# A change to a kernel

A Trainium2 kernel in raw Bass. Each change is traced through the code before it is run; then its result is given, and at the end why.

## The inputs

From the reference program:

~~~python
D_MODEL = 1024
BATCH = 1
SEQ = 512
DEPTH = 2
CHUNK = 64
Q_BLOCK = 128
PLE_DIM = 256
EPS = 1e-6
NEG_INF = -1e30
SGU_WIDTH = 512
SGU_GROUPS = 4
SGU_GROUP_DIM = SGU_WIDTH // SGU_GROUPS
SGU_BLOCK = 128
POOL_WINDOWS = (2, 4, 8, 16)
POOL_WIDTH = 512
POOL_GROUPS = len(POOL_WINDOWS)
POOL_GROUP_DIM = POOL_WIDTH // POOL_GROUPS
MLA_HEADS = 4
MLA_NOPE = 128
MLA_ROPE = 64
MLA_QK = MLA_NOPE + MLA_ROPE
MLA_V = 128
MLA_WIDTH = MLA_HEADS * MLA_V
MLA_Q_RANK = 256
MLA_KV_RANK = 128
ROPE_THETA = 10000.0
SB_HEADS = 4
SB_HEAD_DIM = 128
SB_WIDTH = SB_HEADS * SB_HEAD_DIM
N_BRANCH = 4
IN_SIZES = (SGU_WIDTH, SGU_WIDTH, SGU_WIDTH,
            POOL_WIDTH, POOL_WIDTH,
            MLA_Q_RANK, MLA_KV_RANK, MLA_ROPE, MLA_WIDTH,
            SB_WIDTH, SB_WIDTH, SB_WIDTH, SB_WIDTH,
            N_BRANCH * D_MODEL)
N_IN = sum(IN_SIZES)
kernel_name = 'hybrid_gated_parallel_streaming_block'
~~~

The reference program's inputs, by name, type and shape:

~~~text
x: float32 [1, 512, 1024]
p: float32 [2, 1, 512, 256]
positions: int32 [1, 512]
norm_g: float32 [2, 1024]
w_in: float32 [2, 1024, 9664]
ln_v_g: float32 [2, 512]
ln_v_b: float32 [2, 512]
sgu_w: float32 [2, 4, 128, 128]
sgu_b: float32 [2, 4, 128]
w_a_out: float32 [2, 512, 1024]
pool_w: float32 [2, 4, 128, 128]
pool_scale: float32 [2, 512]
w_b_out: float32 [2, 512, 1024]
cq_norm_g: float32 [2, 256]
w_uq: float32 [2, 256, 768]
ckv_norm_g: float32 [2, 128]
w_ukv: float32 [2, 128, 1024]
q_norm_g: float32 [2, 192]
k_norm_g: float32 [2, 192]
w_c_out: float32 [2, 512, 1024]
w_d_out: float32 [2, 512, 1024]
w_o: float32 [2, 1024, 1024]
w_ple: float32 [2, 256, 1024]
ple_norm_g: float32 [2, 1024]
w_ple_gate: float32 [2, 1024, 1024]
~~~

## The kernel

This version passes the check below. Parts that the changes do not touch are left out, as marked.

~~~python
from contextlib import ExitStack
import numpy as np
import concourse.bass as bass
from concourse import mybir
F32 = mybir.dt.float32
F32R = mybir.dt.float32r
BF16 = mybir.dt.bfloat16
I32 = mybir.dt.int32
U16 = mybir.dt.uint16
ALU = mybir.AluOpType
ACT = mybir.ActivationFunctionType
AXIS_X = mybir.AxisListType.X
P = 128
D_MODEL, SEQ, DEPTH = 1024, 512, 2
KD = D_MODEL // P
TB = SEQ // P
G = 4
PLE = 256
ROPE = 64
HALF = ROPE // 2
QK = P + ROPE
EPS = 1e-6
NEG = -1e30
# ... lines 24 to 28 left out
PAIR = 2
# ... lines 30 to 66 left out
CC, CONSTS = columns(("ident", P), ("ones", P), ("negtri", P), ("neg_i", P), ("mask_c", P), ("mask_d", P),
                     ("keep", 1), ("inv_edge", G * PAD), ("inv_win", G), ("freq", 1))
SM, SMALL = columns(("eps_v", TB), ("root", TB), ("r", TB), ("lat_sum", 2 * TB), ("lat_root", 2 * TB),
                    ("lat_inv", 2 * TB), ("bn", 6 * TB), ("mv", 2 * TB), ("ln_root", TB), ("ln_inv", TB),
# ... lines 71 to 82 stand in the diff
PIECES = ((0, 512), (512, 1024), (1024, TRI))
GROUPS = ((3,), (2, 0), (1,))
TWO_PI = (6.28125, 0.0019350051879882812, 3.019916050561733e-07)
PI_IN = 3.1415925
ROUND = 12582912.0
def after(n):
    assert n >= 0
    return n + 1
# ... lines 91 to 96 left out
def build(nc, x_in, p_in, pos_in, w_in, par_in, rows_in, const_in, out):
    ctx = ExitStack()
    with ctx:
        def sb(name, shape, dt=F32):
            return ctx.enter_context(nc.sbuf_tensor(name, shape, dt))
# ... lines 102 to 104 left out
        WIDE = G * SEQ
# ... lines 106 to 111 left out
        ident = sb("ident", [P, P])
# ... lines 113 to 132 left out
        def plan(start, stop, *items):
            made, o = [], int(start * K)
            for name, shape, dt in items:
                made.append(at(name, o, [P, *shape], dt))
                o += -(-int(np.prod(shape)) * 4 // 32) * 32
            assert o <= stop * K <= ARENA, (items, o)
            return made
        act_hi = at("act_hi", 0, [P, 2 * WIDE], F32R, act_at)
        act_lo = at("act_lo", 2 * WIDE * 4, [P, 2 * WIDE], F32R, act_at)
# ... lines 142 to 158 left out
        lo_1, hi_0, lo_0 = plan(58, 64, *[(n, [SEQ], F32R) for n in ("pool_lo1", "pool_hi0", "pool_lo0")])
        pool_hi, pool_lo = (hi_0, hi_1, hi_2, hi_3), (lo_0, lo_1, lo_2, lo_3)
        (krr,) = plan(83, 84, ("krr", [TB, 2, HALF], F32))
        pos_i, pos_f, freq = plan(22, 23, ("pos_i", [TB], I32), ("pos_f", [TB], F32), ("freq", [G + 1], F32))
        ang, turns, freq_b = plan(22.5, 24, ("ang", [TB, HALF], F32), ("turns", [TB, HALF], F32), ("freq_b", [P], F32))
        (freq_row,) = plan(21.5, 22, ("freq_row", [HALF], F32))
# ... lines 165 to 184 stand in the diff
        dq_hi, dq_lo, dk_hi, dk_lo, z_s, sp, s_hi, s_lo = plan(
            40, 72, *[(n, [SEQ], F32R) for n in ("dq_hi", "dq_lo", "dk_hi", "dk_lo")],
            ("z_s", [TRI], F32), ("sp", [TRI], F32), ("s_hi", [SLOTS * P], F32R), ("s_lo", [SLOTS * P], F32R))
        sz_a, sz_d = plan(81, 85, *[(n, [SEQ], F32) for n in ("sz_a", "sz_d")])
        s_half, s_turned = plan(48, 53, ("s_half", [TRI], F32)) + plan(72, 77, ("s_turned", [TRI], F32))
# ... lines 190 to 199 left out
        ps = ctx.enter_context(nc.psum_tensor("ps", [P, 8 * 512], F32))
        def bank(b, n=512):
            return ps[:, b * 512:b * 512 + n]
        def banks(b, n, width):
            return ps[:, b * 512:(b + n) * 512].rearrange("p (b c) -> p b c", b=n)[:, :, 0:width]
        def sem(name):
            return ctx.enter_context(nc.semaphore(name))
        def sems(names):
            return [sem(n) for n in names.split()]
        landed = [sem(f"landed{d}") for d in range(KD)]
        pos_loaded, par_loaded, const_loaded, rows_loaded, p_loaded, out_stored = sems(
            "pos_loaded par_loaded const_loaded rows_loaded p_loaded out_stored")
        first_hi_made, first_lo_made, last_half = sems("first_hi_made first_lo_made last_half")
        raw_loaded = [sem(f"raw_loaded{s}") for s in range(RING)]
        slot_done = [sem(f"slot_done{s}") for s in range(RING)]
        w_hi_made, w_lo_made, mix_lo_made, mix_hi_kept = sems("w_hi_made w_lo_made mix_lo_made mix_hi_kept")
        dve_step, act_step = sems("dve_step act_step")
        ones_made, consts_made, rope_args, rope_sines, freq_made, freq_ready, freq_taken = sems(
            "ones_made consts_made rope_args rope_sines freq_made freq_ready freq_taken")
        hx_hi_made, hx_made, n_squared, n_summed, n_split, n_total, n_root = sems(
            "hx_hi_made hx_made n_squared n_summed n_split n_total n_root")
        gain_diag, gain_ready, gain_taken, h_scaled, h_hi_made, h_made = sems(
            "gain_diag gain_ready gain_taken h_scaled h_hi_made h_made")
        lat_squared, lat_var, lat_root, lat_scaled, lat_taken, lat_ready, lat_hi_made, lat_made = sems(
            "lat_squared lat_var lat_root lat_scaled lat_taken lat_ready lat_hi_made lat_made")
        ln_var, ln_root, ln_taken, vn_hi_made, ln_made, wsum_ready, off_made = sems(
            "ln_var ln_root ln_taken vn_hi_made ln_made wsum_ready off_made")
        bx_copied, trail_made, v_ready, v_hi_made, v_made = sems("bx_copied trail_made v_ready v_hi_made v_made")
        pool_hi_made, pool_made, p_ready, pooled, bz_tanh, b_made, b_hi_made, act_b_made = sems(
            "pool_hi_made pool_made p_ready pooled bz_tanh b_made b_hi_made act_b_made")
        mix_ready, mix_taken, krr_made = sems("mix_ready mix_taken krr_made")
# ... lines 231 to 238 stand in the diff
            "z_ready z_masked z_log past_made a_exp a_halved a_merged a_made a_split od_ready od_gated od_hi_made act_d_made")
        az_tanh, az_taken, a_gated, a_hi_made, act_a_made, dz_tanh, dz_taken = sems(
            "az_tanh az_taken a_gated a_hi_made act_a_made dz_tanh dz_taken")
        g_tanh, y_ready, y_taken, m_done = sems("g_tanh y_ready y_taken m_done")
        x_moved, ple_hx_made, o_squared, o_summed, o_split, o_total, o_root, o_inv, p_split = sems(
            "x_moved ple_hx_made o_squared o_summed o_split o_total o_root o_inv p_split")
        e_ready, e_taken, gate_scaled, gate_tanh, x_made = sems("e_ready e_taken gate_scaled gate_tanh x_made")
# ... lines 246 to 249 left out
        def sm(name, i=None, n=1):
            s = SM[name]
            return small[:, s] if i is None else small[:, s.start + i:s.start + i + n]
# ... lines 253 to 262 left out
        def by_tile(t, a, b):
            return t[:, a:b].bitcast(U16).rearrange("p (t c u) -> p t u c", c=P, u=2)
        def plane_tiles(t, a, b):
            return t[:, a:b].bitcast(U16).rearrange("p (t u c) -> p t u c", u=2, c=P)
        def slot(q, k=0):
            return (3 * q + k) * P
        def queries_of(t, kb):
# ... lines 270 to 276 stand in the diff
        def tile(t, i, n=SEQ):
            return t[:, i * n:(i + 1) * n]
# ... lines 279 to 336 left out
        def _(sync):
# ... lines 338 to 343 left out
            def turn(lp, first):
                for b in range(first, first + 3):
                    sync.wait_ge(t_split, after(lp * 6 + b))
# ... lines 347 to 354 stand in the diff
            def load_x(d):
                sync.dma_start(tile(x, d), x_in[:, d * SEQ:(d + 1) * SEQ]).then_inc(landed[d], 16)
# ... lines 357 to 373 left out
            for l in range(DEPTH):
                for name in ORDER:
# ... lines 376 to 381 left out
                    if name == "wo0":
                        sync.wait_ge(act_a_made, after(l * G + G - 1))
# ... lines 384 to 389 stand in the diff
                    if l or not (name.startswith("lat") or name == "av0"):
                        load(l, name)
# ... lines 392 to 431 left out
        def _(pe):
# ... lines 433 to 436 left out
            def mm3(o, a_hi, a_lo, b_hi, b_lo, first=True, last=True, skip=False):
                pe.matmul(o, a_hi, b_hi, start=first, stop=False, skip_group_check=skip)
                pe.matmul(o, a_hi, b_lo, start=False, stop=False, skip_group_check=skip)
                return pe.matmul(o, a_lo, b_hi, start=False, stop=last, skip_group_check=skip)
            def project(l, name, b):
                w_hi, w_lo = chunk(l, name)
                for k in range(KD):
                    last = mm3(bank(b), w_hi[:, k, :], w_lo[:, k, :], tile(h_hi, k), tile(h_lo, k), k == 0,
                               k == KD - 1)
                last.then_inc(done(l, name), 1)
            def project_rows(l, name, i, hi, lo, b, n=SEQ, rope_frequencies=False, taken=None):
# ... lines 448 to 450 left out
                for u in range(2):
                    k = 2 * i + u
                    if rope_frequencies and u:
                        pe.wait_ge(freq_made, after(0))
                        pe.wait_ge(lat_taken, after(0))
                        pe.transpose(ps[:, FREQ_AT:FREQ_AT + P], freq_b[:], ident[:]).then_inc(freq_ready, 1)
# ... lines 457 to 467 left out
            def first_rows(c):
# ... lines 469 to 471 left out
                for u in range(2):
                    k = 2 * c + u
                    at_ = [slice(k * SEQ + t * P, k * SEQ + (t + 1) * P) for t in range(TB)]
# ... lines 475 to 579 left out
            def gate_b(l, d, b, before, n):
                pe.wait_ge(before, after(n))
                project(l, f"gb{d}", b)
            def branch_b(l, d, b, before, n):
                pe.wait_ge(before, after(n))
                if d % 2 == 0:
                    chunk(l, f"yb{d // 2}")
                s = number(l, f"yb{d // 2}") % RING
                for k in range(G):
                    if d == 0:
                        pe.wait_ge(act_b_made, after(l * G + k))
                    last = mm3(bank(b), w_hi_t[s][:, d % 2 * G + k, :], w_lo_t[s][:, d % 2 * G + k, :],
                               tile(act_hi, k), tile(act_lo, k), k == 0, k == G - 1)
                last.then_inc(done(l, f"yb{d // 2}") if d % 2 else yb_ready, 1)
            def scores(n):
# ... lines 595 to 600 left out
                for b in (3, 2, 0, 1):
                    keys = (b + 1) * P
                    for q, k in ((qr_hi, kr_hi), (qr_hi, kr_lo), (qr_lo, kr_hi)):
                        for h in range(PAIR):
                            s = 3 * h * 512 + ROW_AT[b]
                            at_ = slice(h * ROPE, (h + 1) * ROPE)
                            last = pe.matmul(ps[:, s:s + keys], q[at_, b * P:keys], k[at_, 0:keys], start=False,
# ... lines 608 to 630 stand in the diff
                w_hi, w_lo = chunk(l, f"kq{p}")
                q_hi = w_hi[:].rearrange("p k c -> p (k c)")
                q_lo = w_lo[:].rearrange("p k c -> p (k c)")
                k_at = slice(2 * PAIR * QK, 2 * PAIR * QK + PAIR * P)
# ... lines 635 to 640 stand in the diff
                               t % 2 == 0, True, True)
                last.then_inc(k_ready, 1)
# ... lines 643 to 653 stand in the diff
                                   q_hi[:, c], q_lo[:, c], k == 0, k == 1)
                last.then_inc(done(l, f"kq{p}"), 1)
                if p == 0:
# ... lines 657 to 663 stand in the diff
                gate_b(l, d + 2, 6, gb_tanh, l * KD + d + 1 - p)
                branch_b(l, d + 2, 7, yb_taken, l * KD + d + 1 - p)
                if p:
                    pe.wait_ge(yb_taken, after(l * KD + d + 1))
# ... lines 668 to 682 stand in the diff
                for b in (3, 2, 0, 1):
                    s, keys = ROW_AT[b], (b + 1) * P
                    last = mm3(ps[:, s:s + keys], tile(dq_hi, b, P), tile(dq_lo, b, P), dk_hi[:, 0:keys],
# ... lines 686 to 700 left out
            def branch(l, name, first, hi, lo, at_, b, signal):
                s = number(l, name) % RING
                for k in range(G):
                    c = slice((at_ + k) * SEQ, (at_ + k + 1) * SEQ)
                    last = mm3(bank(b), w_hi_t[s][:, first + k, :], w_lo_t[s][:, first + k, :], hi[:, c], lo[:, c],
                               k == 0, k == G - 1)
# ... lines 707 to 718 stand in the diff
                    n = n0 + head
                    stick_scores(n)
                    pe.wait_ge(dz_taken if head else act_c_made, after(n - 1 if head else n0 + 3))
                    project(l, f"az{head}", 7)
# ... lines 723 to 770 left out
            def tail(l):
                n0 = l * KD
                pe.wait_ge(m_done, after(n0 + 6))
# ... lines 774 to 779 left out
                pe.wait_ge(m_done, after(n0 + 7))
                out_product(l, "wo0", 0, KD - 1, w0).then_inc(done(l, "wo0"), 1)
                out_product(l, "wo1", 1, KD - 1, w1).then_inc(done(l, "wo1"), 1)
                for d in range(2, KD):
                    if d >= 4:
                        pe.wait_ge(x_moved, after(n0 + d - 4))
# ... lines 786 to 830 left out
        def _(act):
            made = [0]
            def weights_up_to(l, name, ahead=0):
                stop = min(number(l, name) + ahead + 1, DEPTH * CHUNKS)
                for c in range(made[0], stop):
                    s, n = c % RING, width(ORDER[c % CHUNKS])
                    act.wait_ge(raw_loaded[s], loaded_at[c])
                    act.activation(w_hi_t[s][:, 0:n, :], w_raw_t[s][:, 0:n, :], ACT.Copy).then_inc(w_hi_made, 1)
                made[0] = max(made[0], stop)
# ... lines 840 to 860 left out
            def front(l):
# ... lines 862 to 923 left out
                def bz(g, b):
                    act.wait_ge(*end_of(l, f"bz{g}"))
                    act.activation(tile(sz_b, g), bank(b), ACT.Tanh, scale=0.5).then_inc(bz_tanh, 1)
# ... lines 927 to 929 left out
                for t in range(TB):
                    act.wait_ge(v_ready, after(l * TB + t))
                    act.activation(by_head(act_hi[:, WIDE:2 * WIDE], t), bank(t).rearrange("p (h c) -> p h c", h=G),
                                   ACT.Copy).then_inc(v_hi_made, 1)
                bz(1, 4)
                weights_up_to(l, "mix")
                for g in reversed(range(G)):
# ... lines 937 to 940 left out
                    act.activation(tile(pooled_t, g), bank(POOL_BANKS[g]), ACT.Copy, scale=sm("pool_gain", g)).then_inc(
                        pooled, 1)
                def b_high(g):
                    act.wait_ge(b_made, after(l * G + g))
                    act.activation(tile(act_hi, g), bank(BZ_BANKS[g]), ACT.Copy).then_inc(b_hi_made, 1)
# ... lines 946 to 961 left out
            def keys_squared(l, p):
                kb = K_BANK[p]
                act.wait_ge(k_ready, after(l * 2 + p))
                for b in range(2):
                    act.activation(k_sq[:, 2 * b:2 * b + 2].rearrange("p t h c -> p (t h c)"), bank(kb + b),
                                   ACT.Square).then_inc(k_squared, 1)
                act.activation(sm("root", 0), eps[:], ACT.Sqrt)
            def keys_root(l, p):
                weights_up_to(l, f"kq{p}", 2)
                act.wait_ge(k_var, after(l * 2 + p))
                act.activation(sm("qk_root", 8, 8), sm("qk_sum", 8, 8), ACT.Sqrt, bias=eps[:], scale=1.0 / QK).then_inc(
                    k_root, 1)
            def queries_squared(l, p):
                weights_up_to(l, f"kq{p}", 3)
                act.wait_ge(*end_of(l, f"kq{p}"))
# ... lines 977 to 979 left out
            def gate_b(l, d, b):
                act.wait_ge(*end_of(l, f"gb{d}"))
                if l or d > 1:
                    act.wait_ge(yb_taken, after(l * KD + d - 2))
                act.activation(th_b[:, d % 2, :], bank(b), ACT.Tanh, scale=0.5).then_inc(gb_tanh, 1)
            def exponentials(n, h):
                sc = 3 * h * 512
                for k, blocks in enumerate(GROUPS):
# ... lines 988 to 1007 stand in the diff
            def pair_c(l, p):
                d, head, n, lp = 4 * p, PAIR * p, l * G + PAIR * p, l * 2 + p
                kq, kb, fill = f"kq{p}", K_BANK[p], 10 - K_BANK[p]
# ... lines 1011 to 1017 stand in the diff
                for t in range(TB):
                    last = act.activation(q_tok[:, :, t, :], bank(t, PAIR * QK).rearrange("p (h c) -> p h c", h=PAIR)[:, :, 0:P],
# ... lines 1020 to 1027 stand in the diff
                act.wait_ge(q_taken, after(lp))
                split(3)
                split(4)
                act.wait_ge(q_rotated, after(lp))
                split(5)
                gate_b(l, d, fill)
                gate_b(l, d + 1, kb)
                def high(b, o, gain):
                    act.activation(o, flat_tok(b), ACT.Copy, scale=col(l, gain) if gain else 1.0).then_inc(t_hi_made, 1)
                for b, (o, gain) in enumerate(((kn_hi[:, 0], "kn"), (kn_hi[:, 1], "kn"), (kr_hi[:], None),
                                               (qn_hi[:, 0], "qn"))):
                    if b == 3:
                        weights_up_to(l, kq, 5)
# ... lines 1041 to 1047 stand in the diff
                weights_up_to(l, kq, 6)
# ... lines 1049 to 1065 stand in the diff
                weights_up_to(l, f"dk{head}", 3)
            def weights_turned(n, u):
                act.wait_ge(a_merged, after(n * 2 + u))
                for q in ((3,), (2, 0, 1))[u]:
                    o, i, m = slot(q), ROW_AT[q], (q + 1) * P
                    act.activation(s_hi[:, o:o + m], sp[:, i:i + m], ACT.Copy).then_inc(a_made, 1)
            def gate(l, name, i, b):
# ... lines 1073 to 1075 left out
                act.activation(th[:, i % 4, :], bank(b), ACT.Tanh, scale=0.5).then_inc(g_tanh, 1)
                weights_up_to(l, name, 3)
            def heads_d(l):
                for i in range(4):
                    act.wait_ge(*end_of(l, f"dv{i}"))
                    if i == 3:
                        for t in range(TB):
# ... lines 1083 to 1088 stand in the diff
                act.wait_ge(*end_of(l, "au0"))
                weights_up_to(l, "au0", 3)
                for head in range(G):
                    n = l * G + head
                    magnitudes, exps = [], []
                    for k, (a, b) in enumerate(PIECES):
                        act.wait_ge(z_masked, after(n * 3 + k))
                        act.activation(z_s[:, a:b], ps[:, a:b], ACT.Abs).then_inc(act_step, 1)
                        magnitudes.append(own.next())
                    for (a, b), k in zip(PIECES, magnitudes):
                        act.wait_ge(act_step, k)
                        act.activation(z_s[:, a:b], z_s[:, a:b], ACT.Exp, scale=-1.0).then_inc(act_step, 1)
# ... lines 1101 to 1107 left out
                    act.activation(sz_a[:], bank(7), ACT.Tanh, scale=0.5).then_inc(az_tanh, 1)
                    weights_up_to(l, f"az{head}", 3)
                    for k, (a, b) in enumerate(PIECES):
                        act.wait_ge(past_made, after(n * 3 + k))
                        act.activation(sp[:, a:b], sp[:, a:b], ACT.Exp).then_inc(a_exp, 1)
                        act.wait_ge(a_exp, after(n * 3 + k))
                        act.activation(plane_tiles(s_half, a, b), by_tile(sp, a, b), ACT.Copy).then_inc(a_halved, 1)
# ... lines 1115 to 1121 left out
                    act.activation(tile(act_hi, head), bank(6), ACT.Copy).then_inc(a_hi_made, 1)
# ... lines 1123 to 1130 left out
                    act.activation(sz_d[:], bank(7), ACT.Tanh, scale=0.5).then_inc(dz_tanh, 1)
# ... lines 1132 to 1136 left out
                    act.activation(tile(d_hi, head), bank(3), ACT.Copy).then_inc(od_hi_made, 1)
# ... lines 1138 to 1154 left out
            def tail(l):
                n0 = l * KD
                for d in range(KD):
                    act.wait_ge(x_moved, after(n0 + d))
                    if l or d > 1:
                        act.wait_ge(o_summed, after(n0 + d - 2))
# ... lines 1161 to 1198 left out
        def _(dve):
# ... lines 1200 to 1203 left out
            def low(o, src, hi_part):
                return dve.tensor_tensor(o, src, hi_part.bitcast(F32), ALU.subtract)
# ... lines 1206 to 1221 left out
                dve.tensor_copy(ident[:], c_st[:, CC["ident"]])
# ... lines 1223 to 1262 left out
            def front(l):
# ... lines 1264 to 1388 left out
                def b_low(g):
                    dve.wait_ge(b_hi_made, after(l * G + g))
                    low(tile(act_lo, g), bank(BZ_BANKS[g]), tile(act_hi, g)).then_inc(act_b_made, 1)
                pool_split(1)
                pool_split(0)
                for t in range(TB):
                    dve.wait_ge(v_hi_made, after(l * TB + t))
                    low(by_head(act_lo[:, WIDE:2 * WIDE], t), bank(t).rearrange("p (h c) -> p h c", h=G),
                        by_head(act_hi[:, WIDE:2 * WIDE], t)).then_inc(v_made, 1)
# ... lines 1398 to 1417 left out
                for g in range(G):
# ... lines 1419 to 1422 left out
                    dve.scalar_tensor_tensor(mix_t[:, g, :].rearrange("p (t s) -> p t s", t=TB),
                                             bank(g).rearrange("p (t s) -> p t s", t=TB), sm("ln_col", g),
                                             over(mix_off[:, g, :], [P, TB, P], 1), ALU.mult, ALU.add).then_inc(
# ... lines 1426 to 1431 left out
            def branch_b(l, d, b):
                dve.wait_ge(gb_tanh, after(l * KD + d))
                if d % 2:
                    dve.wait_ge(*end_of(l, f"yb{d // 2}"))
                else:
                    dve.wait_ge(yb_ready, after(l * (KD // 2) + d // 2))
                dve.scalar_tensor_tensor(merged[:, d, :], th_b[:, d % 2, :], 1.0, bank(b), ALU.add, ALU.mult).then_inc(
                    yb_taken, 1)
            def maxima(n, h):
                sc = 3 * h * 512
                for k, blocks in enumerate(GROUPS):
                    dve.wait_ge(s_ready, after((n - h) * 3 + 2 * k + h))
                    for b in blocks:
                        o = sc + ROW_AT[b] + b * P + P // 2
                        last = dve.memset(ps[0:P // 2, o:o + P // 2], NEG)
                    settle(last)
                    for b in blocks:
                        s = sc + ROW_AT[b]
                        settle(dve.tensor_reduce(sm("top", h * TB + b), ps[:, s:s + (b + 1) * P], AXIS_X, ALU.max))
                        last = dve.tensor_tensor(sm("bias", h * TB + b), sm("top", h * TB + b),
                                                 sm("neg_rq", b * PAIR + h), ALU.mult)
                    last.then_inc(s_max, 1)
            def probabilities(n, h):
                for k, blocks in enumerate(GROUPS):
                    dve.wait_ge(exp_made, after(n * 3 + k))
# ... lines 1457 to 1477 stand in the diff
                lp = l * 2 + p
                dve.wait_ge(k_squared, after(lp * 2 + 1))
                settle(dve.tensor_reduce(sm("qk_sum", 8, 8), k_sq[:].rearrange("p t h c -> p (t h) c"), AXIS_X, ALU.add))
                pairs = [P, TB, PAIR]
                dve.tensor_tensor(sm("qk_sum", 8, 8).rearrange("p (t h) -> p t h", h=PAIR),
                                  sm("qk_sum", 8, 8).rearrange("p (t h) -> p t h", h=PAIR),
                                  over(sm("kr_sum"), pairs, 2), ALU.add).then_inc(k_var, 1)
            def keys_scaled(l, p):
                lp, kb = l * 2 + p, K_BANK[p]
                dve.wait_ge(k_root, after(lp))
# ... lines 1488 to 1498 left out
            def pair_c(l, p):
                d, head, n, lp = 4 * p, PAIR * p, l * G + PAIR * p, l * 2 + p
                kb, fill = K_BANK[p], 10 - K_BANK[p]
# ... lines 1502 to 1512 stand in the diff
                cos = q_cos[:].rearrange("p t a c -> p t (a c)")
                dve.tensor_tensor(q_rot[:].rearrange("p t h a c -> p t h (a c)"), q, over(cos, wide, 2), ALU.mult)
                dve.tensor_tensor(q_swap[:, :, :, 1, :], q[:, :, :, 0:HALF], over(q_sin[:, :, 0, :], half, 2), ALU.mult)
                settle(dve.tensor_tensor(q_swap[:, :, :, 0, :], q[:, :, :, HALF:ROPE], over(q_sin[:, :, 1, :], half, 2),
# ... lines 1517 to 1523 stand in the diff
                                  (kr_lo[:], kr_hi[:], None), (qn_lo[:, 0], qn_hi[:, 0], "qn"),
                                  (qn_lo[:, 1], qn_hi[:, 1], "qn"), (qr_lo[:], qr_hi[:], None))[b]
                    dve.wait_ge(t_hi_made, after(lp * 6 + b))
                    (gained_low(o, flat_tok(b), col(l, gain), h) if gain else low(o, flat_tok(b), h)).then_inc(t_made, 1)
# ... lines 1528 to 1531 left out
                dve.wait_ge(q_root, after(lp))
# ... lines 1533 to 1539 left out
                branch_b(l, d + 1, kb + 1)
                turned_low(3)
                turned_low(4)
                turned_low(5)
# ... lines 1544 to 1571 stand in the diff
                        dv_made, 1)
                query_d(l, 0)
                key_d(l * G)
                for head in range(G):
# ... lines 1576 to 1583 left out
                    for k, (a, b) in enumerate(PIECES):
                        dve.wait_ge(z_log, after(n * 3 + k))
                        settle(dve.scalar_tensor_tensor(sp[:, a:b], ps[:, a:b], 0.0, z_s[:, a:b], ALU.max, ALU.add))
                        for q in GROUPS[k]:
                            back = slice(ROW_AT[q] + (q + 1) * P - 1, ROW_AT[q] - 1 if ROW_AT[q] else None, -1)
# ... lines 1589 to 1591 left out
                        dve.tensor_tensor(sp[:, a:b], ps[:, a:b], past[:, a:b], ALU.subtract).then_inc(past_made, 1)
                    dve.wait_ge(az_tanh, after(n))
                    dve.scalar_tensor_tensor(sz_a[:], sz_a[:], 1.0, bank(7), ALU.add, ALU.mult).then_inc(az_taken, 1)
# ... lines 1595 to 1601 left out
                    low(tile(act_lo, head), bank(6), tile(act_hi, head)).then_inc(act_a_made, 1)
# ... lines 1603 to 1611 left out
                    dve.scalar_tensor_tensor(sz_d[:], sz_d[:], 1.0, bank(7), ALU.add, ALU.mult).then_inc(dz_taken, 1)
# ... lines 1613 to 1616 left out
                    low(tile(d_lo, head), bank(3), tile(d_hi, head)).then_inc(act_d_made, 1)
            def merge(l):
                t0, y0 = l * 3 * KD, l * 3 * (KD // 2)
                def gated(o, i, b):
                    dve.wait_ge(g_tanh, after(t0 + i))
                    dve.scalar_tensor_tensor(o, th[:, i % 4, :], 1.0, bank(b), ALU.add, ALU.mult).then_inc(y_taken, 1)
                    dve.wait_ge(y_taken, after(t0 + i))
                dve.wait_ge(act_d_made, after(l * G + G - 1))
                for i in range(KD // 2):
                    at_ = [MERGE_BANKS[(12 * i + u) % 8] for u in range(12)]
# ... lines 1627 to 1644 left out
            def tail(l):
                n0 = l * KD
# ... lines 1647 to 1750 left out
def constants():
# ... lines 1752 to 1756 left out
    parts = dict(
        ident=(row == col), ones=np.ones((P, P)), negtri=-1.0 * (row >= col), neg_i=NEG * (row == col),
# ... lines 1759 to 1792 left out
~~~

## The check

Each version is built for the chip and then run in the instruction-level simulator with its race detector on. The run must end, and the outputs must be finite and agree with the reference within bounds. A version can fail by a data race, a semaphore race, a deadlock, NaN or inf, wrong values, a read of memory that it has not written, or a refusal by the build. The simulator fills memory that was never written with NaN and refuses most reads of bytes that still belong to an earlier tile.

## Change 1, to the kernel above

~~~diff
--- before.py
+++ after.py
@@ -71,12 +71,12 @@
                     ("kr_sum", TB), ("qk_sum", 16), ("qk_root", 16), ("qk_inv", 16), ("rq", 8), ("neg_rq", 8),
                     ("top", 8), ("bias", 8), ("total", 8), ("inv_total", 8), ("pool_gain", G), ("ln_col", 2 * G))
 ROW_AT = {3: 0, 2: 512, 0: 896, 1: 1024}
-COL_AT = {0: 0, 1: 512, 3: 896, 2: 1024}
 TRI = 1280
-SLOTS = 14
+SLOTS = 13
+TURNS_C = {"kq1": (0, 0), "yb2": (0, 1), "dv0": (1, 0), "dv2": (1, 1)}
 TURNS_D = {"az1": (0, 0), "dq2": (0, 1), "az2": (1, 0), "dq3": (1, 1), "az3": (2, 0), "gc0": (2, 1), "ga0": (3, 0),
            "gd0": (3, 1)}
-HALVES_D = ((0, 512), (512, TRI))
+PARTS = ((0, 512), (512, TRI))
 BZ_BANKS, K_BANK, POOL_BANKS = (7, 4, 6, 5), (6, 4), (1, 0, 6, 5)
 MERGE_BANKS = (4, 5, 6, 0, 1, 2, 3, 7)
 FREQ_AT = 2 * 512
@@ -165,20 +165,25 @@
         (c_st,) = plan(16, 20, ("c_st", [CONSTS], F32))
         (merged,) = plan(0, 16, ("merged", [KD, SEQ], F32))
         (mix_t,) = plan(16, 24, ("mix_t", [G, SEQ], F32))
-        kn_hi, kn_lo, qn_hi, qn_lo, kr_hi, kr_lo, qr_hi, qr_lo = plan(
-            36, 60, *[(n, [PAIR, SEQ], F32R) for n in ("kn_hi", "kn_lo", "qn_hi", "qn_lo")],
-            *[(n, [SEQ], F32R) for n in ("kr_hi", "kr_lo", "qr_hi", "qr_lo")])
-        (k_sq,) = plan(36, 40, ("k_sq", [TB, PAIR, P], F32))
-        (q_sq,) = plan(44, 50, ("q_sq", [TB, PAIR, QK], F32))
-        k_tok, q_tok, k_rot, q_rot = plan(
-            60, 72, ("k_tok", [PAIR, TB, P], F32), ("q_tok", [PAIR, TB, P], F32),
-            ("k_rot", [TB, PAIR, 2, HALF], F32), ("q_rot", [TB, PAIR, 2, HALF], F32))
-        k_half, k_turned, q_half, q_turned, kr_half, kr_turned, qr_half, qr_turned = plan(
-            36, 60, *[(n, [PAIR, SEQ], F32) for n in ("k_half", "k_turned", "q_half", "q_turned")],
-            *[(n, [SEQ], F32) for n in ("kr_half", "kr_turned", "qr_half", "qr_turned")])
-        prob, pt_hi, pt_lo, sz_c, th_b, tmp = plan(
-            60, 83, ("prob", [TRI], F32), ("pt_hi", [TRI], F32R), ("pt_lo", [TRI], F32R), ("sz_c", [SEQ], F32),
-            ("th_b", [2, SEQ], F32), ("tmp", [SEQ], F32))
+        k_tok, k_rot, q_tok = plan(36, 46, ("k_tok", [PAIR, TB, P], F32), ("k_rot", [TB, PAIR, 2, HALF], F32),
+                                   ("q_tok", [PAIR, TB, P], F32))
+        (q_rot,) = plan(73, 75, ("q_rot", [TB, PAIR, 2, HALF], F32))
+        (k_sq,) = plan(46, 50, ("k_sq", [TB, PAIR, P], F32))
+        (q_sq,) = plan(54, 60, ("q_sq", [TB, PAIR, QK], F32))
+        k_half, k_turned = plan(46, 54, *[(n, [PAIR, SEQ], F32) for n in ("k_half", "k_turned")])
+        kn_hi, kn_lo = plan(46, 54, *[(n, [PAIR, SEQ], F32R) for n in ("kn_hi", "kn_lo")])
+        qr_half, qr_turned = plan(56, 60, *[(n, [SEQ], F32) for n in ("qr_half", "qr_turned")])
+        qr_hi, qr_lo = plan(56, 60, *[(n, [SEQ], F32R) for n in ("qr_hi", "qr_lo")])
+        q_half, q_turned, kr_half, kr_turned = plan(
+            60, 72, *[(n, [PAIR, SEQ], F32) for n in ("q_half", "q_turned")], *[(n, [SEQ], F32) for n in ("kr_half", "kr_turned")])
+        qn_hi, qn_lo, kr_hi, kr_lo = plan(
+            60, 72, *[(n, [PAIR, SEQ], F32R) for n in ("qn_hi", "qn_lo")], *[(n, [SEQ], F32R) for n in ("kr_hi", "kr_lo")])
+        prob = plan(36, 46, ("prob0", [TRI], F32), ("prob1", [TRI], F32))
+        p_half = plan(46, 51, ("p_half0", [TRI], F32)) + plan(60, 65, ("p_half1", [TRI], F32))
+        p_turned = plan(52.5, 57.5, ("p_turned0", [TRI], F32)) + plan(66.5, 71.5, ("p_turned1", [TRI], F32))
+        pt_hi = plan(46, 52.5, ("pt_hi0", [SLOTS * P], F32R)) + plan(60, 66.5, ("pt_hi1", [SLOTS * P], F32R))
+        pt_lo = plan(52.5, 59, ("pt_lo0", [SLOTS * P], F32R)) + plan(66.5, 73, ("pt_lo1", [SLOTS * P], F32R))
+        sz_c, th_b = plan(73, 81, ("sz_c", [2, SEQ], F32), ("th_b", [2, SEQ], F32))
         (q_swap,) = plan(81, 83, ("q_swap", [TB, PAIR, 2, HALF], F32))
         (k_swap,) = plan(13, 14, ("k_swap", [TB, 2, HALF], F32))
         d_hi, d_lo = plan(24, 40, ("d_hi", [WIDE], F32R), ("d_lo", [WIDE], F32R))
@@ -231,8 +236,8 @@
         k_ready, k_squared, k_var, k_root, k_made, q_squared, q_taken, q_var, q_root, q_rotated = sems(
             "k_ready k_squared k_var k_root k_made q_squared q_taken q_var q_root q_rotated")
         t_split, t_merged, t_hi_made, t_made = sems("t_split t_merged t_hi_made t_made")
-        s_ready, s_max, exp_made, p_made, pt_ready, pt_hi_made, pt_made, oc_ready, oc_gated, oc_hi_made, act_c_made = sems(
-            "s_ready s_max exp_made p_made pt_ready pt_hi_made pt_made oc_ready oc_gated oc_hi_made act_c_made")
+        s_ready, s_max, exp_made, p_made, p_halved, pt_merged, pt_hi_made, pt_made, oc_ready, oc_gated, oc_hi_made, act_c_made = sems(
+            "s_ready s_max exp_made p_made p_halved pt_merged pt_hi_made pt_made oc_ready oc_gated oc_hi_made act_c_made")
         gb_tanh, yb_ready, yb_taken, cz_tanh, cz_taken = sems("gb_tanh yb_ready yb_taken cz_tanh cz_taken")
         dv_hi_made, dv_made, dq_made, dk_hi_made, dk_made = sems("dv_hi_made dv_made dq_made dk_hi_made dk_made")
         z_ready, z_masked, z_log, past_made, a_exp, a_halved, a_merged, a_made, a_split, od_ready, od_gated, od_hi_made, act_d_made = sems(
@@ -270,7 +275,10 @@
             o, n = slot(kb, kb), TB - kb
             if n == 1:
                 return t[:, o:o + P]
-            return t[:, o:o + 3 * P * n].rearrange("p (q c) -> p q c", q=n)[:, :, 0:P]
+            back = max(0, o + 3 * P * n - SLOTS * P)
+            return t[:, o - back:o - back + 3 * P * n].rearrange("p (q c) -> p q c", q=n)[:, :, back:back + P]
+        def turned_at(b, lp):
+            return 16 + 16 * after(lp * 2 if b < 2 * PAIR else lp)
         def flat_tok(b):
             t = TURNED[b][0]
             return t.rearrange("p t h a c -> p (t h a c)") if b in (2, 5) else t.rearrange("p t c -> p (t c)")
@@ -347,8 +355,13 @@
                     _, half, turned = TURNED[b]
                     sync.dma_start_transpose(turned.bitcast(U16).rearrange("p (j s) -> p j s", j=2 * TB),
                                              half.bitcast(U16)).then_inc(landed[b], 16)
+            def turn_p(n, h):
+                for u, (a, b) in enumerate(PARTS):
+                    sync.wait_ge(p_halved, after(n * 2 + u))
+                    sync.dma_start_transpose(p_turned[h][:, a:b].bitcast(U16).rearrange("p (j s) -> p j s", s=P),
+                                             p_half[h][:, a:b].bitcast(U16)).then_inc(landed[2 * h + u], 16)
             def turn_d(n, u):
-                a, b = HALVES_D[u]
+                a, b = PARTS[u]
                 sync.wait_ge(a_halved, after(n * 3 + 2 * u))
                 sync.dma_start_transpose(s_turned[:, a:b].bitcast(U16).rearrange("p (j s) -> p j s", s=P),
                                          s_half[:, a:b].bitcast(U16)).then_inc(landed[6 + u], 16)
@@ -384,6 +397,9 @@
                         sync.dma_start(p_raw[:], p_in[l]).then_inc(p_loaded, 16)
                     if name in ("yb1", "gb3", "yb3", "gb7"):
                         turn(l * 2 + (name in ("yb3", "gb7")), 0 if name.startswith("yb") else 3)
+                    if name in TURNS_C:
+                        p, h = TURNS_C[name]
+                        turn_p(l * G + PAIR * p + h, h)
                     if name in TURNS_D:
                         head, u = TURNS_D[name]
                         turn_d(l * G + head, u)
@@ -608,23 +624,17 @@
                                              stop=q is qr_lo, skip_group_check=True)
                             if q is qr_lo and b != 2:
                                 last.then_inc(s_ready, 1)
-            def to_keys(n, h):
-                sc = 3 * h * 512
-                pe.wait_ge(p_made, after(n))
-                for kb in (0, 1, 3, 2):
-                    for qb in range(kb, TB):
-                        o = sc + COL_AT[kb] + (qb - kb) * P
-                        i = ROW_AT[qb] + kb * P
-                        last = pe.transpose(ps[:, o:o + P], prob[:, i:i + P], ident[:])
-                last.then_inc(pt_ready, 1)
             def attend(n, head, b):
+                pe.wait_ge(cz_taken, after(n))
                 pe.wait_ge(pt_made, after(n))
-                at_ = (G + head) * SEQ
+                at_, h = (G + head) * SEQ, head % PAIR
                 for kb in range(TB):
-                    c = slice(COL_AT[kb], COL_AT[kb] + SEQ - kb * P)
                     v = slice(at_ + kb * P, at_ + (kb + 1) * P)
-                    last = mm3(ps[:, b * 512 + kb * P:(b + 1) * 512], act_hi[:, v], act_lo[:, v], pt_hi[:, c], pt_lo[:, c],
-                               kb == 0, kb == TB - 1)
+                    o = ps[:, b * 512 + kb * P:(b + 1) * 512]
+                    if kb < TB - 1:
+                        o = o.rearrange("p (q c) -> p q c", c=P)
+                    last = mm3(o, act_hi[:, v], act_lo[:, v], queries_of(pt_hi[h], kb), queries_of(pt_lo[h], kb), kb == 0,
+                               kb == TB - 1)
                 last.then_inc(oc_ready, 1)
             def pair_c(l, p):
                 d, head, n, lp = 4 * p, PAIR * p, l * G + PAIR * p, l * 2 + p
@@ -635,6 +645,8 @@
                 kb, fill = K_BANK[p], 10 - K_BANK[p]
                 if p == 0:
                     pe.wait_ge(act_b_made, after(l * G + 2))
+                else:
+                    pe.wait_ge(exp_made, after(n * 3 - 1))
                 for t in range(TB):
                     o = ps[:, kb * 512 + t * PAIR * P:kb * 512 + (t + 1) * PAIR * P]
                     last = mm3(o, tile(ckvn_hi, t, P), tile(ckvn_lo, t, P), q_hi[:, k_at], q_lo[:, k_at],
@@ -643,11 +655,6 @@
                 for t in range(TB):
                     if p == 0:
                         pe.wait_ge(mix_taken, after(l * G + t))
-                    else:
-                        if t == 0:
-                            pe.wait_ge(act_c_made, after(n - 2))
-                        if t == 1:
-                            pe.wait_ge(cz_taken, after(n - 1))
                     for k in range(2):
                         c = slice(k * PAIR * QK, (k + 1) * PAIR * QK)
                         last = mm3(bank(t, PAIR * QK), cqn_hi[:, k, t * P:(t + 1) * P], cqn_lo[:, k, t * P:(t + 1) * P],
@@ -657,7 +664,8 @@
                     gate_b(l, d, fill, mix_taken, l * G + 3)
                     branch_b(l, d, fill + 1, act_b_made, l * G + 3)
                 else:
-                    gate_b(l, d, fill, cz_taken, n - 2)
+                    attend(n - 1, head - 1, 7)
+                    gate_b(l, d, fill, act_c_made, n - 2)
                     branch_b(l, d, fill + 1, act_c_made, n - 1)
                 gate_b(l, d + 1, kb, k_made, lp)
                 branch_b(l, d + 1, kb + 1, k_made, lp)
@@ -668,15 +676,12 @@
                 pe.wait_ge(t_made, after(lp * 6 + 5))
                 scores(n)
                 gate_b(l, d + 3, 6, gb_tanh, l * KD + d + 2)
-                to_keys(n, 0)
                 branch_b(l, d + 3, 7, yb_taken, l * KD + d + 2)
-                attend(n, head, 0)
                 pe.wait_ge(gb_tanh, after(l * KD + d + 3))
                 project(l, f"cz{head}", 6)
-                to_keys(n + 1, 1)
-                project(l, f"cz{head + 1}", 1)
                 pe.wait_ge(yb_taken, after(l * KD + d + 3))
-                attend(n + 1, head + 1, 7)
+                project(l, f"cz{head + 1}", 7)
+                attend(n, head, 6)
             def stick_scores(n):
                 pe.wait_ge(dq_made, after(n))
                 pe.wait_ge(dk_made, after(n))
@@ -707,12 +712,14 @@
                 last.then_inc(signal, 1)
             def heads_d(l):
                 n0 = l * G
-                pe.wait_ge(act_c_made, after(n0 + 2))
-                pe.wait_ge(cz_taken, after(n0 + 3))
+                pe.wait_ge(exp_made, after(n0 * 3 + 11))
                 for i in range(4):
                     project_rows(l, f"dv{i}", i, h_hi, h_lo, 0)
+                    if i == 0:
+                        attend(n0 + 3, 3, 7)
                 project(l, "dq0", 4)
                 project(l, "dk0", 5)
+                pe.wait_ge(act_c_made, after(n0 + 2))
                 project(l, "au0", 6)
                 pe.wait_ge(dv_made, after(l * TB + 3))
                 for head in range(G):
@@ -988,20 +995,24 @@
                     act.wait_ge(s_max, after(n * 3 + k))
                     for b in blocks:
                         s = slice(ROW_AT[b], ROW_AT[b] + (b + 1) * P)
-                        last = act.activation(prob[:, s], ps[:, sc + s.start:sc + s.stop], ACT.Exp,
+                        last = act.activation(prob[h][:, s], ps[:, sc + s.start:sc + s.stop], ACT.Exp,
                                               bias=sm("bias", h * TB + b), scale=sm("rq", b * PAIR + h),
                                               accum_out=sm("total", h * TB + b))
                     last.then_inc(exp_made, 1)
+            def half_p(n, h, u):
+                a, b = PARTS[u]
+                act.wait_ge(p_made, after(n * 3 + 2 * u))
+                act.activation(plane_tiles(p_half[h], a, b), by_tile(prob[h], a, b), ACT.Copy).then_inc(p_halved, 1)
             def keys_high(n, h):
-                act.wait_ge(pt_ready, after(n))
-                sc = 3 * h * 512
-                for a, b in PIECES:
-                    act.activation(pt_hi[:, a:b], ps[:, sc + a:sc + b], ACT.Copy).then_inc(pt_hi_made, 1)
+                act.wait_ge(pt_merged, after(n * 2 + 1))
+                for q in (3, 2, 0, 1):
+                    o, i, m = slot(q), ROW_AT[q], (q + 1) * P
+                    act.activation(pt_hi[h][:, o:o + m], prob[h][:, i:i + m], ACT.Copy).then_inc(pt_hi_made, 1)
             def gate_c(l, head, b):
                 act.wait_ge(*end_of(l, f"cz{head}"))
-                if l or head:
-                    act.wait_ge(act_c_made, after(l * G + head - 1))
-                act.activation(sz_c[:], bank(b), ACT.Tanh, scale=0.5).then_inc(cz_tanh, 1)
+                if l or head > 1:
+                    act.wait_ge(act_c_made, after(l * G + head - 2))
+                act.activation(sz_c[:, head % PAIR, :], bank(b), ACT.Tanh, scale=0.5).then_inc(cz_tanh, 1)
             def out_high(n, head, b):
                 act.wait_ge(oc_gated, after(n))
                 act.activation(tile(act_hi, G + head), bank(b), ACT.Copy).then_inc(oc_hi_made, 1)
@@ -1011,7 +1022,6 @@
                 def split(b):
                     act.activation(planes(TURNED[b][1]), halves(flat_tok(b)), ACT.Copy).then_inc(t_split, 1)
                 if p:
-                    keys_squared(l, p)
                     keys_root(l, p)
                     queries_squared(l, p)
                 act.wait_ge(krr_made, after(l))
@@ -1020,8 +1030,11 @@
                                           ACT.Copy)
                 last.then_inc(q_taken, 1)
                 act.wait_ge(k_made, after(lp))
-                for b in range(3):
-                    split(b)
+                split(0)
+                split(1)
+                if p:
+                    out_high(n - 1, head - 1, 7)
+                split(2)
                 weights_up_to(l, kq, 4)
                 act.wait_ge(q_var, after(lp))
                 act.activation(sm("qk_root", 0, 8), sm("qk_sum", 0, 8), ACT.Sqrt, bias=eps[:], scale=1.0 / QK).then_inc(q_root, 1)
@@ -1041,7 +1054,7 @@
                     act.wait_ge(t_merged, after(lp * 4 + b))
                     high(b, o, gain)
                 for b, (o, gain) in ((4, (qn_hi[:, 1], "qn")), (5, (qr_hi[:], None))):
-                    act.wait_ge(landed[b], 16 + 16 * after(lp))
+                    act.wait_ge(landed[b], turned_at(b, lp))
                     act.activation(halves(flat_tok(b)), planes(TURNED[b][2]), ACT.Copy).then_inc(act_step, 1)
                     act.wait_ge(act_step, own.next())
                     high(b, o, gain)
@@ -1049,17 +1062,24 @@
                 gate_b(l, d + 2, 6)
                 weights_up_to(l, kq, 7)
                 exponentials(n, 0)
+                act.wait_ge(s_ready, after(n * 3 + 5))
+                half_p(n, 0, 0)
                 weights_up_to(l, kq, 8)
+                half_p(n, 0, 1)
                 gate_b(l, d + 3, 6)
+                exponentials(n + 1, 1)
+                half_p(n + 1, 1, 0)
+                half_p(n + 1, 1, 1)
                 keys_high(n, 0)
-                exponentials(n + 1, 1)
                 gate_c(l, head, 6)
-                out_high(n, head, 0)
+                weights_up_to(l, kq, 9)
+                gate_c(l, head + 1, 7)
                 keys_high(n + 1, 1)
                 weights_up_to(l, kq, 10)
-                gate_c(l, head + 1, 1)
+                if p == 0:
+                    keys_squared(l, 1)
+                out_high(n, head, 6)
                 weights_up_to(l, kq, 11)
-                out_high(n + 1, head + 1, 7)
             def key_d(l, head):
                 act.wait_ge(*end_of(l, f"dk{head}"))
                 act.activation(dk_hi[:], bank(5), ACT.Copy).then_inc(dk_hi_made, 1)
@@ -1083,6 +1103,8 @@
                             act.activation(by_head(d_hi[:], t), bank(t).rearrange("p (h c) -> p h c", h=G),
                                            ACT.Copy).then_inc(dv_hi_made, 1)
                     weights_up_to(l, f"dv{i}", 3)
+                    if i == 0:
+                        out_high(l * G + 3, 3, 7)
                 act.wait_ge(*end_of(l, "dq0"))
                 weights_up_to(l, "dq0", 3)
                 key_d(l, 0)
@@ -1457,21 +1479,28 @@
                     for b in blocks:
                         s = slice(ROW_AT[b], ROW_AT[b] + (b + 1) * P)
                         settle(dve.reciprocal(sm("inv_total", h * TB + b), sm("total", h * TB + b)))
-                        last = dve.tensor_scalar(prob[:, s], prob[:, s], sm("inv_total", h * TB + b), None, ALU.mult)
-                last.then_inc(p_made, 1)
+                        last = dve.tensor_scalar(prob[h][:, s], prob[h][:, s], sm("inv_total", h * TB + b), None, ALU.mult)
+                    last.then_inc(p_made, 1)
+            def merge_p(h, lp):
+                for u, (a, b) in enumerate(PARTS):
+                    dve.wait_ge(landed[2 * h + u], 16 + 16 * after(lp * 2 + 1))
+                    dve.tensor_copy(by_tile(prob[h], a, b), plane_tiles(p_turned[h], a, b)).then_inc(pt_merged, 1)
             def keys_low(n, h):
-                sc = 3 * h * 512
-                for k, (a, b) in enumerate(PIECES):
-                    dve.wait_ge(pt_hi_made, after(n * 3 + k))
-                    last = low(pt_lo[:, a:b], ps[:, sc + a:sc + b], pt_hi[:, a:b])
+                for k, q in enumerate((3, 2, 0, 1)):
+                    o, i, m = slot(q), ROW_AT[q], (q + 1) * P
+                    dve.wait_ge(pt_hi_made, after(n * TB + k))
+                    last = low(pt_lo[h][:, o:o + m], prob[h][:, i:i + m], pt_hi[h][:, o:o + m])
                 last.then_inc(pt_made, 1)
             def gate_c(n, b):
                 dve.wait_ge(cz_tanh, after(n))
-                dve.scalar_tensor_tensor(sz_c[:], sz_c[:], 1.0, bank(b), ALU.add, ALU.mult).then_inc(cz_taken, 1)
+                dve.scalar_tensor_tensor(sz_c[:, n % PAIR, :], sz_c[:, n % PAIR, :], 1.0, bank(b), ALU.add,
+                                         ALU.mult).then_inc(cz_taken, 1)
+            def out_gated(n, b):
                 dve.wait_ge(cz_taken, after(n))
-            def branch_c(n, head, b):
                 dve.wait_ge(oc_ready, after(n))
-                dve.scalar_tensor_tensor(bank(b), bank(b), 0.5, sz_c[:], ALU.mult, ALU.mult).then_inc(oc_gated, 1)
+                dve.scalar_tensor_tensor(bank(b), bank(b), 0.5, sz_c[:, n % PAIR, :], ALU.mult, ALU.mult).then_inc(
+                    oc_gated, 1)
+            def out_low(n, head, b):
                 dve.wait_ge(oc_hi_made, after(n))
                 low(tile(act_lo, G + head), bank(b), tile(act_hi, G + head)).then_inc(act_c_made, 1)
             def keys_summed(l, p):
@@ -1502,11 +1531,14 @@
                 if p:
                     keys_summed(l, p)
                     keys_scaled(l, p)
+                    out_gated(n - 1, 7)
                 for u in range(2):
                     dve.wait_ge(q_squared, after(lp * TB + 2 * u + 1))
                     last = dve.tensor_reduce(sm("qk_sum", 4 * u, 4),
                                              q_sq[:, 2 * u:2 * u + 2].rearrange("p t h c -> p (t h) c"), AXIS_X, ALU.add)
                 last.then_inc(q_var, 1)
+                if p:
+                    out_low(n - 1, head - 1, 7)
                 dve.wait_ge(q_taken, after(lp))
                 wide, half = [P, TB, PAIR, ROPE], [P, TB, PAIR, HALF]
                 q = banks(0, TB, PAIR * QK).rearrange("p t (h c) -> p t h c", h=PAIR)[:, :, :, P:QK]
@@ -1517,7 +1549,7 @@
                                          ALU.mult))
                 dve.tensor_tensor(q_rot[:], q_rot[:], q_swap[:], ALU.add).then_inc(q_rotated, 1)
                 def merge_halves(b):
-                    dve.wait_ge(landed[b], 16 + 16 * after(lp))
+                    dve.wait_ge(landed[b], turned_at(b, lp))
                     dve.tensor_copy(halves(flat_tok(b)), planes(TURNED[b][2])).then_inc(t_merged, 1)
                 def turned_low(b):
                     o, h, gain = ((kn_lo[:, 0], kn_hi[:, 0], "kn"), (kn_lo[:, 1], kn_hi[:, 1], "kn"),
@@ -1544,28 +1576,31 @@
                 branch_b(l, d + 2, 7)
                 maxima(n, 0)
                 probabilities(n, 0)
+                maxima(n + 1, 1)
+                probabilities(n + 1, 1)
+                branch_b(l, d + 3, 7)
+                merge_p(0, lp)
                 keys_low(n, 0)
-                maxima(n + 1, 1)
-                branch_b(l, d + 3, 7)
-                probabilities(n + 1, 1)
                 gate_c(n, 6)
-                branch_c(n, head, 0)
+                merge_p(1, lp)
+                gate_c(n + 1, 7)
                 keys_low(n + 1, 1)
-                gate_c(n + 1, 1)
-                branch_c(n + 1, head + 1, 7)
-                dve.wait_ge(act_c_made, after(n + 1))
+                out_gated(n, 6)
+                out_low(n, head, 6)
             def query_d(l, head):
                 dve.wait_ge(*end_of(l, f"dq{head}"))
                 settle(dve.tensor_scalar(dq_hi[:], bank(4), Q_SCALE_D, None, ALU.mult))
                 gained_low(dq_lo[:], bank(4), Q_SCALE_D, dq_hi[:]).then_inc(dq_made, 1)
             def merge_weights(n, u):
-                a, b = HALVES_D[u]
+                a, b = PARTS[u]
                 dve.wait_ge(landed[6 + u], 16 + 16 * after(n))
                 dve.tensor_copy(by_tile(sp, a, b), plane_tiles(s_turned, a, b)).then_inc(a_merged, 1)
             def key_d(n):
                 dve.wait_ge(dk_hi_made, after(n))
                 low(dk_lo[:], bank(5), dk_hi[:]).then_inc(dk_made, 1)
             def heads_d(l):
+                out_gated(l * G + 3, 7)
+                out_low(l * G + 3, 3, 7)
                 for t in range(TB):
                     dve.wait_ge(dv_hi_made, after(l * TB + t))
                     low(by_head(d_lo[:], t), bank(t).rearrange("p (h c) -> p h c", h=G), by_head(d_hi[:], t)).then_inc(
~~~

### Trace

1. Hunks in order.
 - Constants: `COL_AT` goes, `SLOTS` 14 to 13, `TURNS_C` added, `HALVES_D` renamed `PARTS`.
 - Plan: k_tok, q_tok, k_rot, q_rot, k_sq, q_sq, halves, prob, pt, sz_c moved or doubled; `tmp` gone.
 - Semaphores: `pt_ready` out, `p_halved` and `pt_merged` in.
 - `queries_of` shifts back; `turned_at` added.
 - Sync: `turn_p` on landed[0..3] at four chunk names.
 - PE: `to_keys` removed; `attend` reads slots; attends in banks 6 and 7; waits moved.
 - ACT: `half_p`, `keys_high`, two sz_c halves, new order.
 - DVE: `merge_p`, `keys_low`, `out_gated`/`out_low`, new order.

2. Slots. `slot(q,k)=(3q+k)*P`; `keys_high` writes q=3 at slots 9..12, q=2 at 6..8, q=0 at 0, q=1 at 3,4. Does `queries_of` stay inside 13? kb=0: slots 0,3,6,9 (12 wide). kb=1: o=4, 4+9=13, back 0, giving 4,7,10. kb=2: o=8, 8+6=14, back=P, start 7, columns P..2P, giving 8 and 11. kb=3: slot 12. All are written slots and match slot(q,kb). Output `(q c)` starts at kb*P, so the query order agrees.

3. Landed counts. x gives 16. Pair lp=0: turn waits 16+16*after(0)=32, `merge_p` waits 16+16*after(1)=48. lp=1: turned_at gives 64, merge_p gives 80. b=3 is below 2*PAIR, so it counts double; b=4,5 keep 32, 48. Can two DMAs on one count be mistaken? `turn_p` waits p_halved, behind p_made, behind DVE's merges and the scores; the next `turn` waits t_split, behind k_made, behind DVE's merge_p. Each full count is waited on before the next DMA, which the Trainium skill's DMA page asks for ("Why a DMA increments its semaphore by 16").

4. p_made is now three per head. half_p u=0 waits after(3n), row block 3, columns 0..512; u=1 waits after(3n+2), all blocks. Correct. pt_merged: keys_high waits after(2n+1). pt_hi_made is four per head; keys_low waits n*4+k. Counts agree.

5. SBUF during pair 0 (K units). prob0 36-41 and prob1 41-46 lie over k_tok, k_rot, q_tok. Exponentials follow s_max, scores and t_made 5, so the lows have been read. p_half0 46-51 lies over kn_hi/kn_lo, which head 1's scores also read. `act.wait_ge(s_ready, after(n * 3 + 5))` is the sixth s_ready of the pair, given by b=1, h=1, the last of `scores`. Closed. p_turned0 52.5-57.5 over kn_lo and qr_hi, and p_half1/p_turned1 over qn and kr_hi, come after it.

6. pt_hi0 46-52.5 over p_half0: both DMAs have landed, since merge_p waited and pt_merged was waited on. pt_lo0 52.5-59 over p_turned0 is written by DVE in keys_low, which waits pt_hi_made, raised by ACT after its wait on pt_merged. pt_hi1 60-66.5 and pt_lo1 66.5-73 behave alike. SLOTS*P*4=6656 bytes=6.5K, which fits exactly.

7. Pair 1's early writes. ACT `keys_squared(l, 1)` writes k_sq 46-50 over pt_hi0 while head 0's attend may read it? It waits k_ready(lp=1), set by a matmul issued after attend(n,head,6), and the TensorE page says matmuls complete in order. Closed. k_tok and k_rot by DVE follow keys_low(n+1), which waited for ACT's keys_high. ACT's q_tok 42-46 over prob1: keys_root waited k_var, issued by DVE after keys_low. q_sq 54-60 over pt_lo0: after head 0's attend.

8. kr_half 68-70 lies over pt_lo1, read by attend(n-1) late. `split(2)` stands after `out_high(n - 1, head - 1, 7)`, which waits oc_gated, behind oc_ready. q_half 60-64 over pt_hi1 is later still. split(0), split(1) go to 46-50 only, free after k_made. q_rot 73-75 over sz_c half 0: ACT's out_high(n-2) waited oc_gated of out_gated(n-2), and DVE's out_low(n-2) waited oc_hi_made; half 1 at 75-77 keeps head n-1's gate. ACT's next gate_c over q_rot comes after the pair's scores.

9. PSUM. Pair 1's keys go to banks 4,5 and queries to 0..3, behind exp_made after(n*3-1): for n=2 that is 6, all exps of heads 0 and 1, and each exp followed its maxima. Bank 6: cz0 waits gb_tanh d+3; attend(n) waits cz_taken(n), after both ACT and DVE read it. Bank 7: cz1 waits yb_taken d+3; attend(n+1) waits cz_taken(n+1). gate_b at 6 waits act_c_made n-2, branch at 7 waits n-1. heads_d: exp_made after(3*n0+11)=12 covers banks 0..5, au0 in bank 6 waits act_c_made n0+2, az0 in bank 7 waits n0+3. No bank has two engines unordered.

10. Deadlock? Sync at kq1 waits p_halved of head 0. From the PE and act calls, kq0 +8 is cz1 and +9 is kq1; ACT before half_p(n,0,1) asks only up to +8. Head 1's turn is at yb2 (+11); ACT asks +9 after keys_high(n,0) and +10 after keys_high(n+1,1), both loaded ahead of that turn except that +9 and +10 follow head 0's, already issued. +11 is asked after out_high(n), later than p_halved. Pair 1 is the same with dv0 and dv2.

11. Cross-engine end of pair. DVE: merge_p(0), keys_low(n), gate_c(n), merge_p(1), gate_c(n+1), keys_low(n+1), out_gated(n). ACT: keys_high(n), gate_c(head), gate_c(head+1), keys_high(n+1), keys_squared, out_high(n). PE: cz0, cz1, attend(n), pair 1's keys. keys_squared needs PE past attend(n), which needs pt_made n and cz_taken n, both earlier on DVE. Pair 1: out_gated(n-1) needs attend after the query products, which need nothing further. heads_d: attend follows dv0, and ACT's out_high follows its wait on dv0. No cycle.

12. Heads D reuse: dk_hi 44-46 over prob1 by ACT comes after oc_gated(n0+3), d_lo over prob0 is DVE after its reads, behind its wait on dv_hi_made, and s_turned 72-77 comes after sz_c's last read. Fine.

13. Left out: what the front keeps at 46-50 and 73-75 when pair 0 first writes k_sq and q_rot, other uses of `tmp` or `COL_AT`, and RING. Nothing printed shows a conflict.

14. Forecast: no fault found in the printed lines. The riskiest new access is p_half0 over keys that head 1's scores also read, and it stands behind the s_ready wait of n*3+5; next is kr_half over pt_lo1, closed by out_high before split(2). A pass is expected, with the hidden front placements as the remaining doubt.

Verdict before the run: it passes the check (chance of passing: 77 in 100).

### Result

The version passed the check. It also gave the right result on a Trainium2 chip.

## Why change 1 passed

A near version failed with a data race:

~~~text
RaceCondition: Single-core race (core 0)
WRITE(k_turned_118) without proper synchronization with prior op READ(q_sq_112) which is DVE instruction #163, but this WRITE is only synchronized with DVE instructions through #161. The current op is SDMA packets on HWDGE queue of SP (qSPDynamicHW) engines 0,1,2,3,4,5,6,7,8,9,10,11,12,13,14,15 (#74 on engine 0).
Prior Instruction I-10461 : DVE TensorReduce wait:S[q_squared]>=2 out=[dt.float32@small_set+80:[[188, 128], [1, 4]]] in=[dt.float32@q_sq_112_set:[[1536, 128], [192, 4], [1, 192]]] op=AluOpType.add axis=AxisListType.X 
[cut]
~~~

From that version to this one (the hunks that bear on the fault; one other is left out):

~~~diff
--- before.py
+++ after.py
@@ -166,22 +166,23 @@
         (merged,) = plan(0, 16, ("merged", [KD, SEQ], F32))
         (mix_t,) = plan(16, 24, ("mix_t", [G, SEQ], F32))
-        kn_hi, kn_lo, qn_hi, qn_lo, kr_hi, kr_lo, qr_hi, qr_lo = plan(
-            36, 60, *[(n, [PAIR, SEQ], F32R) for n in ("kn_hi", "kn_lo", "qn_hi", "qn_lo")],
-            *[(n, [SEQ], F32R) for n in ("kr_hi", "kr_lo", "qr_hi", "qr_lo")])
-        (k_sq,) = plan(36, 40, ("k_sq", [TB, PAIR, P], F32))
-        (q_sq,) = plan(42.5, 48.5, ("q_sq", [TB, PAIR, QK], F32))
-        k_tok, k_rot, q_tok, q_rot = plan(
-            62, 74, ("k_tok", [PAIR, TB, P], F32), ("k_rot", [TB, PAIR, 2, HALF], F32),
-            ("q_tok", [PAIR, TB, P], F32), ("q_rot", [TB, PAIR, 2, HALF], F32))
-        k_half, k_turned, q_half, q_turned, kr_half, kr_turned, qr_half, qr_turned = plan(
-            36, 60, *[(n, [PAIR, SEQ], F32) for n in ("k_half", "k_turned", "q_half", "q_turned")],
-            *[(n, [SEQ], F32) for n in ("kr_half", "kr_turned", "qr_half", "qr_turned")])
-        pt_hi, pt_lo = [0, 0], [0, 0]
-        pt_hi[0], pt_lo[0], pt_hi[1], pt_lo[1], prob_0, prob_1, sz_c, th_b = plan(
-            36, 81, *[(f"{n}{h}", [SLOTS * P], F32R) for h in range(PAIR) for n in ("pt_hi", "pt_lo")],
-            ("prob_0", [TRI], F32), ("prob_1", [TRI], F32), ("sz_c", [2, SEQ], F32), ("th_b", [2, SEQ], F32))
-        prob = (prob_0, prob_1)
-        p_half = plan(36, 41, ("p_half0", [TRI], F32)) + plan(49, 54, ("p_half1", [TRI], F32))
-        p_turned = plan(42.5, 47.5, ("p_turned0", [TRI], F32)) + plan(55.5, 60.5, ("p_turned1", [TRI], F32))
+        k_tok, k_rot, q_tok = plan(36, 46, ("k_tok", [PAIR, TB, P], F32), ("k_rot", [TB, PAIR, 2, HALF], F32),
+                                   ("q_tok", [PAIR, TB, P], F32))
+        (q_rot,) = plan(73, 75, ("q_rot", [TB, PAIR, 2, HALF], F32))
+        (k_sq,) = plan(46, 50, ("k_sq", [TB, PAIR, P], F32))
+        (q_sq,) = plan(54, 60, ("q_sq", [TB, PAIR, QK], F32))
+        k_half, k_turned = plan(46, 54, *[(n, [PAIR, SEQ], F32) for n in ("k_half", "k_turned")])
+        kn_hi, kn_lo = plan(46, 54, *[(n, [PAIR, SEQ], F32R) for n in ("kn_hi", "kn_lo")])
+        qr_half, qr_turned = plan(56, 60, *[(n, [SEQ], F32) for n in ("qr_half", "qr_turned")])
+        qr_hi, qr_lo = plan(56, 60, *[(n, [SEQ], F32R) for n in ("qr_hi", "qr_lo")])
+        q_half, q_turned, kr_half, kr_turned = plan(
+            60, 72, *[(n, [PAIR, SEQ], F32) for n in ("q_half", "q_turned")], *[(n, [SEQ], F32) for n in ("kr_half", "kr_turned")])
+        qn_hi, qn_lo, kr_hi, kr_lo = plan(
+            60, 72, *[(n, [PAIR, SEQ], F32R) for n in ("qn_hi", "qn_lo")], *[(n, [SEQ], F32R) for n in ("kr_hi", "kr_lo")])
+        prob = plan(36, 46, ("prob0", [TRI], F32), ("prob1", [TRI], F32))
+        p_half = plan(46, 51, ("p_half0", [TRI], F32)) + plan(60, 65, ("p_half1", [TRI], F32))
+        p_turned = plan(52.5, 57.5, ("p_turned0", [TRI], F32)) + plan(66.5, 71.5, ("p_turned1", [TRI], F32))
+        pt_hi = plan(46, 52.5, ("pt_hi0", [SLOTS * P], F32R)) + plan(60, 66.5, ("pt_hi1", [SLOTS * P], F32R))
+        pt_lo = plan(52.5, 59, ("pt_lo0", [SLOTS * P], F32R)) + plan(66.5, 73, ("pt_lo1", [SLOTS * P], F32R))
+        sz_c, th_b = plan(73, 81, ("sz_c", [2, SEQ], F32), ("th_b", [2, SEQ], F32))
         (q_swap,) = plan(81, 83, ("q_swap", [TB, PAIR, 2, HALF], F32))
         (k_swap,) = plan(13, 14, ("k_swap", [TB, 2, HALF], F32))
~~~

The easiest break was a plane transpose landing on a buffer that DVE still reads. ACT makes `split(0)` and `split(1)` after only `act.wait_ge(k_made, after(lp))`. Sync waits `t_split` and its DMA writes `k_turned`. The DVE reduction over `q_sq` ends in `q_var`, which ACT waits on only after `split(2)`.

In the near version `k_half` is 36 to 40 K and `k_turned` 40 to 44 K, but `q_sq` is 42.5 to 48.5 K. The message names that pair: the SP queue's write of `k_turned_118` against DVE #163, a reduction with `wait:S[q_squared]>=2`, while the write is ordered only through #161. That reduction reads 768 floats, 42.5 to 45.5 K, so it meets the second head's half of `k_turned`, 42 to 44 K. #161 is likely in the `k_made` chain.

Here `k_turned` is 50 to 54 K and `q_sq` 54 to 60 K, so they are disjoint. Of what now overlies `q_sq`, `qr_half` and `qr_turned` are filled first, and only after `q_rotated`, which DVE issues behind both reductions; `qr_hi`, `qr_lo`, `p_turned0` and `pt_lo0` are filled later still. The kernel before the change had them apart too, 40 to 44 and 44 to 50 K. The rule, that a DMA's write over bytes that another engine reads needs a wait covering the last reader, comes from the message.

The near version also lacks `act.wait_ge(s_ready, after(n * 3 + 5))`; that alone was not run.

The trace in hindsight. Steps 5 to 8 carried the forecast, mainly the `s_ready` wait: three counted blocks for two heads give six increments, and `n * 3 + 5` asks for the sixth. The trace never compared `q_sq` with `k_turned`, the pair that raced in the near version; step 7 set `q_sq` only against `pt_lo0`, so that danger was passed over rather than closed. Step 10 rested on the chunk order and ring depth, partly left out, and step 7 on unprinted writers. The result settles step 13's doubts about the front's buffers for the check, and the separate chip run gave right values.

To carry over. When a change repacks an arena, compare each DMA destination with every buffer it overlaps, and check that the chain the DMA waits on includes that buffer's last reader, not an earlier instruction on the same engine.
